# A change to a kernel

A Trainium2 kernel in raw Bass. Each change is traced through the code before it is run; then its result is given, and at the end why.

## The inputs

From the reference program:

~~~python
D_MODEL = 2048
BATCH = 1
SEQ = 256
DEPTH = 2
CHUNK = 64
N_MIXERS = 2
Q_BLOCK = 128
MLA_HEADS = 16
QK_NOPE = 128
QK_ROPE = 64
V_HEAD = 128
Q_LORA = 512
KV_LORA = 512
ROPE_THETA = 10000.0
MLA_QK = QK_NOPE + QK_ROPE
MLA_WIDTH = MLA_HEADS * V_HEAD
MLA_IN = Q_LORA + KV_LORA + QK_ROPE + MLA_WIDTH
ML_HEADS = 8
ML_QK = 128
ML_V = 256
ML_QK_WIDTH = ML_HEADS * ML_QK
ML_WIDTH = ML_HEADS * ML_V
CONV_W = 4
ML_IN = 2 * ML_QK_WIDTH + 2 * ML_WIDTH + 2 * ML_HEADS + ML_WIDTH
ALPHA = (2 * DEPTH) ** 0.25
BETA = (8 * DEPTH) ** -0.25
EPS = 1e-6
DEPTH_2 = 1
HEAD_DIM = 128
N_HEADS_A = D_MODEL // 256
N_KV_A = max(1, N_HEADS_A // 4)
N_HEADS_B = D_MODEL // 256
GRID_W = 64
NA_ROWS = 8
NA_COLS = 16
ROPE_AXIS_DIM = HEAD_DIM // 2
D_FF = -(-(8 * D_MODEL) // (3 * 256)) * 256
NORM_EPS = 1e-6
D_IN = sum(IN_SPLITS)
_drawn_inputs = setup_inputs
def setup_inputs(seed=0):
    out = dict(first_inputs(seed))
    for name, value in second_inputs(seed + 1).items():
        if name != "x":
            out[name + "_2"] = value
    return out
def setup_inputs(seed=0):
    import zlib
    import numpy as np
    out = dict(_drawn_inputs(seed))
    spreads = {}
    factors = {'mla_q_norm': 8.0,
     'mla_kv_norm': 8.0,
     'ml_conv_b': 8.0,
     'ml_head_norm': 8.0,
     'b_ada_2': 3.21,
     'norm1_w_2': 8.0,
     'q_norm_w_2': 8.0,
     'k_norm_w_2': 8.0,
     'nat_rpb_2': 8.0,
     'norm2_w_2': 3.644}
    for name, (base, spread) in spreads.items():
        noise = np.random.default_rng([zlib.crc32(name.encode()), seed]).standard_normal(out[name].shape)
        drawn = base * np.exp(spread * noise) if base else spread * noise
        out[name] = __import__('jax').numpy.asarray(drawn.astype(out[name].dtype))
    for name, factor in factors.items():
        out[name] = (out[name] * factor).astype(out[name].dtype)
    return out
~~~

## The kernel

This version passes the check below. Parts that the changes do not touch are left out, as marked.

~~~python
from contextlib import ExitStack
import concourse.bass as bass
from concourse import mybir
import numpy as np
ALU = mybir.AluOpType
ACT = mybir.ActivationFunctionType
AX_X = mybir.AxisListType.X
F32 = mybir.dt.float32
F32R = mybir.dt.float32r
I32 = mybir.dt.int32
P = 128
SEQ = 256
TOK = SEQ // P
D = 2048
KD = D // P
COLS = 1024
HALF = 512
RING = 4
# ... lines 19 to 26 left out
N_A, N_KV, HD = 8, 2, 128
GRID_W, NA_COLS, REL_R, REL_C = 64, 16, 6, 31
HD_SCALE = float(HD) ** -0.5
D_FF = 5632
KF = D_FF // P
FFN_PASSES = D_FF // HALF
# ... lines 33 to 55 left out
B_KB = B_QB + 16
B_VB = B_KB + 16
B_MERGE = B_VB + 16
B_WO = B_MERGE + 96
B_FFN = B_WO + 32
B_DOWN = B_FFN + 16 * FFN_PASSES
TURN_PLAN = (
    "c:dve z0:act kr:act krt@0:act z1@1:act cT:split8 krT:act qn0@1:act qn1:act qr:act kn0:dve kn1:act qrT:dve "
# ... lines 64 to 73 stand in the diff
SPLIT_BASE = {}
_total = {"act": 0, "dve": 0, "split": 0, "taps": 0, "product": 0}
_group, _last = 1, {0: None, 1: None}
for _entry in TURN_PLAN:
    _name, _who = _entry.split(":")
    _name, _, _at = _name.partition("@")
# ... lines 80 to 85 left out
    FREED[_name] = (_kind, _total[_kind])
# ... lines 87 to 103 left out
ADA_BESIDE = {"z0": 16, "z1": 16, "mo0": 16, "mo1": 16, "mlq": 4, "mlk": 12, "mv0": 14, "mv1": 20, "mo_0": 18,
              "mo_1": 18, "mz0": 6, "mz1": 6, "lo0": 16, "lo1": 14,
              "qa": 16, "kb": 8, "vb": 16, "ga0": 12, "ga1": 12, "gb0": 12, "gb1": 12, "oa0": 4, "ob0": 4, "oa1": 4,
# ... lines 107 to 112 stand in the diff
N_UNITS = sum(ADA_BESIDE.values()) // KD
def two_block_kernel(nc, positions, x, xT, pack, const, gate_b, qk_norm, rpbT, mla_w_in, mla_w_qb, mla_w_kvb,
                     mla_w_out, ml_w_in, ml_w_out, ln_w, ln_b, w_ada, b_ada, w_in, w_oa, w_ob, w_out, w_gate, w_up,
# ... lines 116 to 118 left out
    with ExitStack() as ctx:
        def at(name, kb, shape, dt=F32):
            return nc.alloc_sbuf_tensor_at(name, shape, dt, offset=BASE + int(kb * K))
        def sem(name):
            return ctx.enter_context(nc.semaphore(name))
        raw = at("raw", 0, [P, RING, COLS])
        hi = at("hi", 16, [P, RING, COLS], F32R)
        lo = at("lo", 32, [P, RING, COLS], F32R)
        XH = at("XH", 48, [P, KD, SEQ], F32R)
        XL = at("XL", 64, [P, KD, SEQ], F32R)
        X = at("X", 80, [P, TOK, D])
# ... lines 130 to 164 left out
        qa_tok = at("qa_tok", 128, [P, TOK, N_A, HD])
        yaL = at("yaL", 128, [P, N_A, SEQ], F32R)
        g_row = at("g_row", 136, [P, D])
        qaT = at("qaT", 144, [P, N_A, SEQ])
        yaH = at("yaH", 144, [P, N_A, SEQ], F32R)
        qbT = at("qbT", 152, [P, N_A, SEQ])
        ybH = at("ybH", 152, [P, N_A, SEQ], F32R)
# ... lines 172 to 185 stand in the diff
        xsq = at("xsq", 64, [P, 2 * TOK, COLS])
        g2_row = at("g2_row", 96, [P, D])
        final_row = at("final_row", 56, [P, D])
        tmp = at("tmp", 200, [P, COLS])
        ident = at("ident", 204, [P, P])
# ... lines 191 to 202 left out
        nmax2 = at("nmax2", 206.96875, [P, 32])
        rsum2 = at("rsum2", 207.09375, [P, 32])
        rinv2 = at("rinv2", 207.21875, [P, 32])
# ... lines 206 to 237 left out
        ps = ctx.enter_context(nc.psum_tensor("ps", [P, 8 * HALF], F32))
        w_landed = [sem(f"w_landed{i}") for i in range(RING)]
        hi_ready, lo_ready = sem("hi_ready"), sem("lo_ready")
        block_done = sem("block_done")
        tiles_turned = sem("tiles_turned")
        turn_done = sem("turn_done")
        tile_split = sem("tile_split")
        taps_done = sem("taps_done")
        product_done = sem("product_done")
        freed_sem = {"act": sem("act_freed"), "dve": sem("dve_freed"), "split": tile_split, "taps": taps_done,
                     "product": product_done}
        ada_landed = [sem(f"ada_landed{i}") for i in range(RING)]
        ada_used = sem("ada_used")
        acc_zero = sem("acc_zero")
        bias_landed = [sem(f"bias_landed{i}") for i in range(4)]
        s_dve, s_act = sem("s_dve"), sem("s_act")
        events = {}
        def ev(name):
            if name not in events:
                events[name] = sem("e_" + name)
            return events[name]
# ... lines 259 to 267 stand in the diff
            o = PACK[name][0] + k
            return pk[:, o:o + 1]
        def complete(name):
            if name in BANKS_BEFORE:
                return tiles_turned, BANKS_BEFORE[name] + 4
            return (block_done, LAST_BLOCK[name]) if name in LAST_BLOCK else (turn_done, TURN_COUNT[name])
        def grp(name):
            return GROUP[name] * 4 * HALF
        def T(name, tok, w=COLS):
            g = grp(name) + tok * 2 * HALF
            return ps[:, g:g + w]
        def landed(n, j):
            two = max(0, min(n + 1, B_DOWN) - B_FFN)
            two = (two + RING - 1 - j) // RING if two > 0 else 0
            return 16 * (n // RING + 1 + two)
        def acc_part(u):
            vec, part = u // 4, (u % 4) * HALF
# ... lines 285 to 287 left out
        flat = "p a b -> p (a b)"
# ... lines 289 to 292 left out
        def _(sp):
            def rows(w, k):
                return w[bass.ds(k * P, P), :] if not isinstance(k, int) else w[k * P:(k + 1) * P, :]
            def stream(n0, nb, source):
                first = 0
                if n0 == 0:
                    for j in range(RING):
                        dst, src = source(j, j)
# ... lines 301 to 303 left out
                    first = 1
                with sp.Fori(first, nb // RING) as g:
                    for j in range(RING):
                        dst, src = source(RING * g + j, j)
# ... lines 308 to 373 left out
        def _(pool):
# ... lines 375 to 426 left out
            pool.wait_ge(*complete("gates"))
# ... lines 428 to 441 left out
            for part in range(2):
                load("rel", rel[64 * part:64 * part + 31, :, :], rpbT[:, :, 5:11])
                load("rel", rel[64 * part + 32:64 * part + 63, :, :], rpbT[:, :, 4:10])
            ada_units(11, 12)
# ... lines 446 to 454 stand in the diff
        def _(act):
            own = [0]
            def link(ins):
                own[0] += 1
                ins.then_inc(s_act, 1)
                act.wait_ge(s_act, own[0])
            def hi_block(n, j, count):
                act.wait_ge(w_landed[j], count)
                if not isinstance(n, int) or n >= RING:
                    act.wait_ge(block_done, n - RING + 1)
                nc.scalar.copy(hi[:, j, :], raw[:, j, :]).then_inc(hi_ready, 1)
            def first4(n0):
                for j in range(RING):
                    hi_block(n0 + j, j, landed(n0 + j, j))
            def first3(n0):
                for j in range(RING - 1):
                    hi_block(n0 + j, j, landed(n0 + j, j))
            def fourth(n0):
                hi_block(n0 + 3, 3, landed(n0 + 3, 3))
            def rest(n0, nb, g0=1):
                c0 = landed(n0, 0)
                with act.Fori(g0, nb // RING) as g:
                    for j in range(RING):
                        hi_block(RING * g + (n0 + j), j, 16 * g + c0)
            def rest_blocks(n0, b0, b1, before=lambda b: None):
                for b in range(b0, b1):
                    before(b)
                    hi_block(n0 + b, b % RING, landed(n0 + b, b % RING))
# ... lines 483 to 487 left out
            def each_tok(name, dst, func=None, scale=1.0, width=COLS, src=lambda ap: ap):
                turn(name)
                for tok in range(TOK):
                    if func is not None:
                        ins = nc.scalar.activation(dst(tok), src(T(name, tok, width)), func)
                    elif scale != 1.0:
                        ins = nc.scalar.mul(dst(tok), src(T(name, tok, width)), scale)
                    else:
                        ins = nc.scalar.copy(dst(tok), src(T(name, tok, width)))
                ins.then_inc(freed_sem["act"], 1)
            def whole(name, dst, scale=1.0, width=4 * HALF):
                g = turn(name)
                src = ps[:, g:g + width]
                (nc.scalar.mul(dst, src, scale) if scale != 1.0 else nc.scalar.copy(dst, src)) \
                    .then_inc(freed_sem["act"], 1)
# ... lines 503 to 516 left out
            def half_squares(q, event, scratch, toks=range(TOK)):
                for tok in toks:
                    act.wait_ge(ev(event), 2 * q + tok + 1)
                    nc.scalar.activation(scratch(tok, q), X[:, tok, q * COLS:(q + 1) * COLS], ACT.Square,
                                         accum_out=ss[:, 2 * q + tok:2 * q + tok + 1]).then_inc(ev("x_squares"), 1)
# ... lines 522 to 524 left out
                nc.scalar.mul(h_norm[:, 0, :], X[:, 0, :], ry[:, 0:1]).then_inc(ev("h_normed"), 1)
            def attention(S, units, pr, prT, nm, rs, keys, H):
                for i in range(units + 6):
# ... lines 528 to 534 stand in the diff
                        nc.scalar.copy(prT[:, u % 2, 0:nk], ps[:, b:b + nk]).then_inc(S["copied"], 1)
                    if i < units:
                        u = i
                        nk = keys(u)
# ... lines 539 to 550 stand in the diff
                if q == 0:
                    first4(B_C)
            act.wait_ge(ev("pack"), 16)
# ... lines 554 to 560 left out
            for i in range(4):
                if i >= 2:
                    act.wait_ge(ev("c_squares"), i - 1)
                nc.scalar.activation(tmp[:, (i % 2) * HALF:(i % 2 + 1) * HALF], ps[:, g + i * HALF:g + (i + 1) * HALF],
                                     ACT.Square, accum_out=ss[:, i:i + 1]).then_inc(ev("c_squares"), 1)
            act.wait_ge(ev("small1"), 16)
            nc.scalar.copy(small_hi[:, :, :], small_raw[:, :, :]).then_inc(ev("small_hi"), 1)
# ... lines 568 to 570 left out
            act.wait_ge(*complete("kr"))
            nc.scalar.copy(krf[:, :], ps[0:ROPE, grp("kr"):grp("kr") + SEQ]).then_inc(freed_sem["act"], 1)
# ... lines 573 to 694 left out
            for name, kc0, kc1 in (("biasa", 0, 40), ("biasb", 40, GRID_W)):
# ... lines 696 to 701 left out
                ins.then_inc(freed_sem["act"], 1)
# ... lines 703 to 705 left out
            act.wait_ge(freed_sem["dve"], FREED["ada1"][1])
# ... lines 707 to 715 left out
            each_tok("kva", lambda t: kva_tok[:, t].rearrange(flat), width=HALF)
            rest(B_QB, 16)
            first4(B_KB)
            whole("qb", qbT[:, :, :].rearrange(flat), HD_SCALE)
# ... lines 720 to 740 stand in the diff
            first4(B_WO)
            for name in ("mTa", "mTb"):
                g = grp(name)
# ... lines 744 to 762 left out
            act.wait_ge(freed_sem["dve"], FREED["ada2"][1])
# ... lines 764 to 798 left out
        def _(dve):
# ... lines 800 to 806 left out
            def link(ins):
                after(mark(ins))
            def lo_block(n, j):
                dve.wait_ge(hi_ready, n + 1)
                nc.vector.tensor_tensor(lo[:, j, :], raw[:, j, :], hi[:, j, :].bitcast(F32), ALU.subtract) \
                  .then_inc(lo_ready, 1)
            def ada_block(u, k):
                acc, init = acc_part(u)
                m = 16 * u + k
                if k == 0:
                    dve.wait_ge(bias_landed[init], 16)
                else:
                    dve.wait_ge(ada_used, m)
                dve.wait_ge(ada_landed[m % RING], 16 * (m // RING + 1))
                nc.vector.scalar_tensor_tensor(out=acc, in0=ada_raw[:, m % RING, :], scalar=c_act[:, k:k + 1], in1=acc,
                                               op0=ALU.mult, op1=ALU.add).then_inc(ada_used, 1)
            def first4(n0):
                for j in range(RING):
                    lo_block(n0 + j, j)
            def first3(n0):
                for j in range(RING - 1):
                    lo_block(n0 + j, j)
            def rest(n0, nb, name=None, hooks=(), g0=1):
                if name not in ADA_BESIDE and not hooks:
                    with dve.Fori(g0, nb // RING) as g:
                        for j in range(RING):
                            lo_block(RING * g + (n0 + j), j)
                    return
                rest_blocks(n0, RING, nb, nb, name, hooks)
            def rest_blocks(n0, b0, b1, nb, name=None, hooks=(), before=lambda b: None, beside=None):
                name, start = beside or (name, 0)
                nb -= start
                count = ADA_BESIDE.get(name, 0)
                for b in range(b0, b1):
                    before(b)
                    lo_block(n0 + b, b % RING)
                    done = b - start - RING
                    for m in range(count * done // (nb - RING), count * (done + 1) // (nb - RING)):
                        ada_block((ADA_FIRST[name] + m) // KD, (ADA_FIRST[name] + m) % KD)
                    if done < len(hooks):
                        hooks[done]()
# ... lines 848 to 891 left out
            def last_residual(name, tok):
                if tok == 0:
                    dve.wait_ge(ev(name + "_half"), 1)
# ... lines 895 to 901 left out
                else:
                    free(ins)
                    dve.wait_ge(freed_sem["dve"], FREED[name][1])
# ... lines 905 to 909 left out
            def split_operand(part, event, n0):
                for k, n in ((0, 1), (1, 1), (2, 2), (4, 2), (6, 2)) if part == 0 else ((k, 2) for k in range(8, 16, 2)):
# ... lines 912 to 917 left out
                    nc.vector.tensor_tensor(l, src, h.bitcast(F32), ALU.subtract).then_inc(tile_split, 1)
            def attention(S, units, nm, rs, ri, yt, keys, prepare, gate, H, L):
                inverse = {}
                for i in range(units + 6):
# ... lines 922 to 928 stand in the diff
                          .then_inc(S["maxed"], 1)
                    if 1 <= i <= units:
                        u = i - 1
                        dve.wait_ge(S["exped"], u + 1)
                        mark(nc.vector.reciprocal(ri[:, u:u + 1], rs[:, u:u + 1]))
# ... lines 934 to 940 stand in the diff
                            dve.wait_ge(S["backed"], (u - 4) // 2 + 1)
                        if gate is None:
# ... lines 943 to 947 left out
                                                                 op1=ALU.mult)
                        ins.then_inc(S["scaled"], 1)
# ... lines 950 to 956 stand in the diff
            nc.vector.memset(ones[:, :], 1.0).then_inc(ev("ones"), 1)
            for q in range(4):
                dve.wait_ge(ev("x_hi"), q + 1)
                nc.vector.tensor_tensor(XL[:, 4 * q:4 * q + 4, :], xT_raw[:, 4 * q:4 * q + 4, :],
                                        XH[:, 4 * q:4 * q + 4, :].bitcast(F32), ALU.subtract).then_inc(ev("x_lo"), 1)
# ... lines 962 to 1304 left out
            def rope_heads(x, heads, tok, event):
# ... lines 1306 to 1318 left out
                def sums():
                    mark(nc.vector.tensor_tensor(x0, t[0], t[1], ALU.subtract))
                    nc.vector.tensor_tensor(x1, t[2], t[3], ALU.add).then_inc(ev(event), 1)
# ... lines 1322 to 1324 left out
            def wait_tables():
                dve.wait_ge(ev("tables2"), 64)
                dve.wait_ge(freed_sem["act"], FREED["qa"][1])
            def wait_kva():
                dve.wait_ge(freed_sem["act"], FREED["kva"][1])
# ... lines 1330 to 1335 left out
            rest(B_QB, 16, "qb", [wait_tables] + steps[0:10])
# ... lines 1337 to 1340 left out
            def add_window(c0, c1):
                def do():
                    if c0 == 0:
                        dve.wait_ge(ev("window"), 16)
                        dve.wait_ge(freed_sem["act"], FREED["biasb"][1])
                    v = na_bias[:, c0:c1].rearrange("p c h i -> p c (h i)")
                    mark(nc.vector.tensor_tensor(
# ... lines 1348 to 1371 stand in the diff
                for tok in range(TOK):
                    if tok == 0:
# ... lines 1374 to 1381 stand in the diff
                first3(n0) if n == 3 else first4(n0)
                turn(name)
                q = n // 2
# ... lines 1385 to 1391 stand in the diff
                free(ins)
                if n == 1:
# ... lines 1394 to 1408 left out
            def gated_token(name, q, tok, row, event):
# ... lines 1410 to 1413 left out
                else:
                    free(ins)
                    dve.wait_ge(freed_sem["dve"], FREED[name][1])
                nc.vector.tensor_tensor(xs, xs, tmp[:, :], ALU.add).then_inc(ev(event), 1)
# ... lines 1418 to 1451 left out
            for p in range(FFN_PASSES):
                n0 = B_FFN + 16 * (p + 1)
                nb = 16 if p < FFN_PASSES - 1 else KF
# ... lines 1455 to 1485 left out
        def _(pe):
            mm = nc.tensor.matmul
            def start(name):
                if LAST_IN_GROUP[name] is not None:
                    kind, n = FREED[LAST_IN_GROUP[name]]
                    pe.wait_ge(freed_sem[kind], n)
# ... lines 1492 to 1518 stand in the diff
                    for b in range(b1 - RING, b1):
# ... lines 1520 to 1533 stand in the diff
                        o = g + m * SEQ
                        ins = mm(ps[:, o:o + SEQ], w[:, j, m * P:(m + 1) * P], x(k),
                                 start=first and lead and m % 2 == 0, stop=last and w is lo, skip_group_check=True)
                ins.then_inc(block_done, 1)
            def feature_major(name, n0, nb, H, L, need=None, blocks=None):
                b0, b1 = blocks or (0, RING)
                g = start(name) if b0 == 0 else grp(name)
                for b in range(b0, b1):
                    pe.wait_ge(lo_ready, n0 + b + 1)
# ... lines 1543 to 1545 left out
                if nb > RING and blocks is None:
                    with pe.Fori(1, nb // RING) as gg:
                        for j in range(RING):
                            pe.wait_ge(lo_ready, RING * gg + (n0 + j + 1))
# ... lines 1550 to 1560 left out
            def transposes(name, tiles, waits={}):
                g = start(name)
                for n, (o, src) in enumerate(tiles):
                    if n in waits:
                        pe.wait_ge(*waits[n])
                    ins = nc.tensor.transpose(ps[0:src.shape[1], g + o:g + o + P], src, ident[:, :])
                    if name in BANKS_BEFORE and n % 4 == 3:
                        ins.then_inc(tiles_turned, 1)
                if name not in BANKS_BEFORE:
                    done(ins)
# ... lines 1571 to 1582 left out
            def operand_tiles(src, k0):
                return [(k * SEQ + tok * P, src[:, tok, (k0 + k) * P:(k0 + k + 1) * P])
                        for k in range(8) for tok in range(TOK)]
            def attention(S, units, pr, prT, yt, keys, operands, values):
                for i in range(units + 6):
# ... lines 1588 to 1594 stand in the diff
                        for n, (q, kk) in enumerate(ops):
                            ins = mm(ps[:, b:b + nk], q, kk, start=(n == 0), stop=(n == len(ops) - 1),
                                     skip_group_check=True)
# ... lines 1598 to 1604 stand in the diff
                        for t in range(keys(u) // P):
                            ins = nc.tensor.transpose(ps[:, b + t * P:b + (t + 1) * P], pr[:, u % 3, t * P:(t + 1) * P],
                                                      ident[:, :])
# ... lines 1608 to 1614 stand in the diff
                        n = keys(u) // P
                        for t in range(n):
                            ins = mm(ps[:, b:b + P], prT[:, u % 2, t * P:(t + 1) * P], values(u, t), start=(t == 0),
                                     stop=(t == n - 1), skip_group_check=True)
                        ins.then_inc(S["summed"], 1)
                    if i >= 6 and i % 2 == 0:
                        h = (i - 6) // 2
                        pe.wait_ge(S["scaled"], 2 * h + 2)
# ... lines 1623 to 1629 stand in the diff
            token_major("c", B_C, 16, XH, XL, lambda k: (ev("x_lo"), k // 4 + 1))
            token_major("z0", B_Z, 16, XH, XL)
            small_linear("kr", ROPE, 1)
            g = start("krt")
            pe.wait_ge(ev("ident"), 16)
            pe.wait_ge(freed_sem["act"], FREED["kr"][1])
# ... lines 1636 to 1654 left out
            pe.wait_ge(freed_sem["act"], FREED["v0"][1])
            def mla_operands(u):
                h, blk = u // 2, u % 2
                r0 = (h % 2) * ROPE
                t, nk = slice(blk * P, (blk + 1) * P), P * (1 + blk)
# ... lines 1660 to 1742 left out
            def ada_row(name, units):
                g = start(name)
                pe.wait_ge(ada_used, 16 * units)
                for n in range(4):
                    ins = mm(ps[:, g + n * HALF:g + (n + 1) * HALF], ones[:, :], acc_g[:, n * HALF:(n + 1) * HALF],
                             start=True, stop=True, skip_group_check=True)
                done(ins)
            pe.wait_ge(ev("toep_r"), 1)
            pe.wait_ge(ev("rel_parts"), 1)
            for name, kc0, kc1 in (("biasa", 0, 40), ("biasb", 40, GRID_W)):
                g = start(name)
                for kc in range(kc0, kc1):
                    o = g + (kc - kc0) // 10 * HALF + (kc - kc0) % 10 * N_A * REL_R
                    c0 = GRID_W - 1 - kc
# ... lines 1757 to 1763 left out
            h_tiles = chunks_ready("hTa")
            token_major("qa", B_QA, 16, XH, XL, h_tiles, blocks=(0, 5))
            pe.wait_ge(ev("h_normed"), 3)
            transposes("hTb", operand_tiles(h_norm, 8))
            token_major("qa", B_QA, 16, XH, XL, h_tiles, blocks=(5, 16))
# ... lines 1769 to 1801 stand in the diff
            ada_columns("ada2", 20, lambda: (start("h2Ta"), turn_first("h2Ta", h_norm, h2_ready, first_token)))
            turn_first("h2Ta", h_norm, h2_ready, second_token)
# ... lines 1804 to 1814 left out
            h2_tiles = chunks_ready("h2Ta")
            token_major("ffn0", B_FFN, 16, XH, XL, h2_tiles, blocks=(0, 5))
            pe.wait_ge(ev("h_normed"), 6)
            transposes("h2Tb", operand_tiles(h_norm, 8))
            token_major("ffn0", B_FFN, 16, XH, XL, h2_tiles, blocks=(5, 16))
# ... lines 1820 to 1846 left out
    tok = np.arange(SEQ)
# ... lines 1848 to 1888 left out
~~~

## The check

Each version is built for the chip and then run in the instruction-level simulator with its race detector on. The run must end, and the outputs must be finite and agree with the reference within bounds. A version can fail by a data race, a semaphore race, a deadlock, NaN or inf, wrong values, a read of memory that it has not written, or a refusal by the build. The simulator fills memory that was never written with NaN and refuses most reads of bytes that still belong to an earlier tile. The race detector takes semaphore waits and drains, with what follows from them, as order. Queue order serves between TensorE's matmuls and transposes, except in the row-tile case below; on another engine it does not order a compute instruction's write after an earlier compute instruction's read, whatever the distance. It also counts as data races, when nothing orders them, two engines on one PSUM bank and 32-partition quadrant, reads included; two matmuls from different row tiles of one tiling mode into one bank and quadrant; and two Pool instructions in which different Q7 cores both read or both write the same 16 partitions, the cores being counted from each operand's start partition. A wait on an engine's compute instruction covers its earlier compute instructions. Most reads of SBUF or PSUM bytes last written under another tensor's name are refused, padding included.

## Change 1, to the kernel above

~~~diff
--- before.py
+++ after.py
@@ -64,10 +64,10 @@
     "v0:act v1:act mo0@1:dve mo1:dve "
     "x1Ta@1:split5 mlq:taps8 x1Tb:split4 mlk@1:taps8 mv0:act gates:dve mv1@1:act mo_0:act mo_1:act mz0:act mz1@0:act "
     "yTa:split8 lo0:dve yTb:split8 lo1@1:dve "
-    "biasa:act biasb:act ada1:dve hTa@1:split5 qa:act hTb:split4 kva@1:act qb:act kb:act vb:act g1:act qaT:act kaT:act "
-    "ga0@0:act ga1:act gb0:act gb1:act oa0:dve ob0:dve oa1:dve ob1:dve mTa:split4 wo0:dve mTb:split4 wo1@0:dve "
-    "ada2@1:dve h2Ta:split5 ffn0:product1 h2Tb@0:split4 ffn1@0:product1").split() \
-    + [f"ffn{i}:product1" for i in range(2, FFN_PASSES)] + ["down0:dve", "g2:act", "down1@1:dve"]
+    "biasa:act biasb:act ada1:dve hTa@1:split5 qa:act hTb:split4 kva@1:act qb:act kb:act g1@1:act qaT@1:act kaT@1:act vb@0:act "
+    "ga0@1:act ga1@1:act gb0@1:act gb1:act oa0:dve ob0:dve oa1:dve ob1:dve mTa:split4 wo0:dve mTb:split4 wo1@1:dve "
+    "ada2@0:dve h2Ta:split5 ffn0:product1 h2Tb@1:split4 ffn1@1:product1").split() \
+    + [f"ffn{i}:product1" for i in range(2, FFN_PASSES)] + ["down0:dve", "g2:act", "down1@0:dve"]
 GROUP = {}
 LAST_IN_GROUP = {}
 FREED = {}
@@ -107,6 +107,17 @@
               "ob1": 4, "wo0": 12, "wo1": 12}
 for _p in range(1, 9):
     ADA_BESIDE[f"ffn{_p}"] = 8
+CASTS = {}
+for _slot in range(48):
+    _q, _r = divmod(_slot, 16)
+    if (_q < 2 and _r in (12, 13)) or (_q > 0 and _r in (0, 1)):
+        CASTS[_slot] = ()
+    elif (_q < 2 and _r in (14, 15)) or (_q > 0 and _r in (2, 3)):
+        _b = 16 * (_q + (_r > 3)) + (2 * (_r - 14) if _r > 3 else 2 * _r)
+        CASTS[_slot] = (_b, _b + 1)
+    else:
+        CASTS[_slot] = (_slot + 4,)
+assert [_b for _s in range(48) for _b in CASTS[_s]] == list(range(4, 52))
 ADA_FIRST = {}
 for _name, _n in ADA_BESIDE.items():
     ADA_FIRST[_name] = sum(ADA_BESIDE[_m] for _m in ADA_FIRST)
@@ -172,14 +183,13 @@
         kbT = at("kbT", 160, [P, N_A, SEQ])
         ybL = at("ybL", 160, [P, N_A, SEQ], F32R)
         vb_tok = at("vb_tok", 168, [P, TOK, N_A * HD])
-        sig_a = at("sig_a", 168, [P, TOK, D])
-        sig_b = at("sig_b", 184, [P, TOK, D])
+        sig_a = [at("sig_a0", 104, [P, TOK, COLS]), at("sig_a1", 168, [P, TOK, COLS])]
+        sig_b = [at("sig_b0", 176, [P, TOK, COLS]), at("sig_b1", 184, [P, TOK, COLS])]
         kva_tok = at("kva_tok", 176, [P, TOK, 4, HD])
         kaT = at("kaT", 180, [P, N_KV, SEQ])
         na_bias = at("na_bias", 182, [P, GRID_W, N_A, REL_R])
         prob2 = at("prob2", 194, [P, 3, SEQ])
         probT2 = at("probT2", 197, [P, 2, SEQ])
-        y_tok2 = at("y_tok2", 199, [P, 4, P])
         merged = sig_a
         FH = at("FH", 112, [P, KF, SEQ], F32R)
         FL = at("FL", 156, [P, KF, SEQ], F32R)
@@ -259,9 +269,16 @@
         def att_sems(tag):
             return {n: sem(f"{tag}_{n}") for n in ("scored", "maxed", "exped", "turned", "copied", "summed", "scaled",
                                                    "backed", "hi", "lo")}
-        A1, A3 = att_sems("mla"), att_sems("blk")
-        def bank(S, n):
-            return ((n + 4) % 8 if S is A1 else n) * HALF
+        A1 = att_sems("mla")
+        A3 = {n: sem(f"blk_{n}") for n in ("scored", "maxed", "exped", "normed", "turned", "copied", "summed", "hi",
+                                           "lo")}
+        def bank(n):
+            return (n + 4) % 8 * HALF
+        def score_slot(u):
+            return u % 2 * HALF
+        turn_slot, value_slot = 2 * HALF, 3 * HALF
+        def blk_head(h):
+            return (ybH, ybL, h) if h < N_A else (yaH, yaL, h - N_A)
         M2 = {n: sem(f"ml_{n}") for n in ("prep", "prepc", "st", "bc", "arg", "exp", "w", "pv", "h", "sq", "y",
                                           "hi")}
         def col(name, k):
@@ -446,9 +463,10 @@
             pool.wait_ge(*complete("ada1"))
             init_acc(2, acc_s[:, :, :].rearrange(flat), 3 * D, 2 * D, 3)
             ada_units(12, 15)
-            pool.wait_ge(*complete("g1"))
+            ada_units(15, 20)
+            pool.wait_ge(*complete("mTa"))
             init_acc(3, acc_g[:, :], 5 * D, D, 4)
-            ada_units(15, N_UNITS)
+            ada_units(20, N_UNITS)
             pool.wait_ge(*complete("ffn10"))
             load("final_row", *bcast(final_row[:, :], final_w))
         @block.scalar
@@ -528,7 +546,7 @@
                     if 2 <= i < units + 2:
                         u = i - 2
                         nk = keys(u)
-                        b = bank(S, 3 + u % 2)
+                        b = bank(3 + u % 2)
                         act.wait_ge(S["turned"], u + 1)
                         if u >= 2:
                             act.wait_ge(S["summed"], u - 1)
@@ -539,12 +557,12 @@
                         act.wait_ge(S["maxed"], u + 1)
                         if u >= 3:
                             act.wait_ge(S["turned"], u - 2)
-                        nc.scalar.activation(pr[:, u % 3, 0:nk], ps[:, bank(S, u % 3):bank(S, u % 3) + nk], ACT.Exp,
+                        nc.scalar.activation(pr[:, u % 3, 0:nk], ps[:, bank(u % 3):bank(u % 3) + nk], ACT.Exp,
                                              bias=nm[:, u:u + 1], accum_out=rs[:, u:u + 1]).then_inc(S["exped"], 1)
                     if i >= 6 and i % 2 == 0:
                         h = (i - 6) // 2
                         act.wait_ge(S["backed"], h + 1)
-                        nc.scalar.copy(H(h), ps[:, bank(S, 7):bank(S, 7) + SEQ]).then_inc(S["hi"], 1)
+                        nc.scalar.copy(H(h), ps[:, bank(7):bank(7) + SEQ]).then_inc(S["hi"], 1)
             for q in range(4):
                 act.wait_ge(ev(f"xT{q}"), 16)
                 nc.scalar.copy(XH[:, 4 * q:4 * q + 4, :], xT_raw[:, 4 * q:4 * q + 4, :]).then_inc(ev("x_hi"), 1)
@@ -720,21 +738,60 @@
             rest(B_KB, 16)
             first4(B_VB)
             whole("kb", kbT[:, :, :].rearrange(flat))
-            rest(B_VB, 16)
+            def turned_before(b):
+                if b == 11:
+                    whole("g1", g_row[:, :])
+                if b == 13:
+                    whole("qaT", qaT[:, :, :].rearrange(flat), HD_SCALE)
+                if b == 15:
+                    whole("kaT", kaT[:, :, :].rearrange(flat), width=2 * SEQ)
+            rest_blocks(B_VB, 4, 16, turned_before)
             first3(B_MERGE)
             each_tok("vb", lambda t: vb_tok[:, t, :])
-            whole("g1", g_row[:, :])
-            whole("qaT", qaT[:, :, :].rearrange(flat), HD_SCALE)
-            whole("kaT", kaT[:, :, :].rearrange(flat), width=2 * SEQ)
-            attention(A3, 32, prob2, probT2, nmax2, rsum2, lambda u: SEQ,
-                      lambda h: yaH[:, h, :] if h < N_A else ybH[:, h - N_A, :])
             fourth(B_MERGE)
-            rest(B_MERGE, 16)
-            for n, (name, sig) in enumerate((("ga0", sig_a), ("ga1", sig_a), ("gb0", sig_b), ("gb1", sig_b))):
-                first4(B_MERGE + 16 * (n + 1))
-                c0 = n % 2 * COLS
-                each_tok(name, lambda t: sig[:, t, c0:c0 + COLS], ACT.Sigmoid)
-                rest(B_MERGE + 16 * (n + 1), 16 if n < 3 else 8)
+            def blk_step(i):
+                if i < 32:
+                    act.wait_ge(A3["maxed"], i + 1)
+                    if i >= 3:
+                        act.wait_ge(A3["turned"], i - 2)
+                    o = score_slot(i)
+                    nc.scalar.activation(prob2[:, i % 3, :], ps[:, o:o + SEQ], ACT.Exp, bias=nmax2[:, i:i + 1],
+                                         accum_out=rsum2[:, i:i + 1]).then_inc(A3["exped"], 1)
+                if i >= 3 and i % 2 and i < 34:
+                    h = (i - 3) // 2
+                    act.wait_ge(A3["turned"], 2 * h + 2)
+                    if h:
+                        act.wait_ge(A3["summed"], h)
+                    nc.scalar.copy(probT2[:, :, :].rearrange(flat), ps[:, turn_slot:turn_slot + HALF]) \
+                      .then_inc(A3["copied"], 1)
+                if i >= 4 and i % 2 == 0:
+                    h = (i - 4) // 2
+                    H, _, hh = blk_head(h)
+                    act.wait_ge(A3["summed"], h + 1)
+                    nc.scalar.copy(H[:, hh, :], ps[:, value_slot:value_slot + SEQ]).then_inc(A3["hi"], 1)
+            def gate_half(name, tok, dst):
+                if tok == 0:
+                    act.wait_ge(ev(name + "_half"), 1)
+                    nc.scalar.activation(dst[:, 0, :], T(name, 0), ACT.Sigmoid).then_inc(ev(name + "_freed0"), 1)
+                else:
+                    act.wait_ge(*complete(name))
+                    nc.scalar.activation(dst[:, 1, :], T(name, 1), ACT.Sigmoid).then_inc(freed_sem["act"], 1)
+            for slot in range(48):
+                for b in CASTS[slot]:
+                    hi_block(B_MERGE + b, b % RING, landed(B_MERGE + b, b % RING))
+                if slot < 36:
+                    blk_step(slot)
+                if slot in (14, 16):
+                    gate_half("ga0", (slot - 14) // 2, sig_a[0])
+                if slot in (30, 32):
+                    act.wait_ge(A3["summed"], N_A)
+                    gate_half("ga1", (slot - 30) // 2, sig_a[1])
+            act.wait_ge(A3["lo"], 2 * N_A)
+            each_tok("gb0", lambda t: sig_b[0][:, t, :], ACT.Sigmoid)
+            rest(B_MERGE + 48, 16)
+            first4(B_MERGE + 64)
+            each_tok("gb1", lambda t: sig_b[1][:, t, :], ACT.Sigmoid)
+            rest(B_MERGE + 64, 8)
             for n in range(3):
                 first4(B_MERGE + 72 + 8 * n)
                 rest(B_MERGE + 72 + 8 * n, 8)
@@ -922,7 +979,7 @@
                     if i < units:
                         u = i
                         nk = keys(u)
-                        b = bank(S, u % 3)
+                        b = bank(u % 3)
                         dve.wait_ge(S["scored"], u + 1)
                         prepare(u, b, nk)
                         nc.vector.tensor_reduce(nm[:, u:u + 1], ps[:, b:b + nk], AX_X, ALU.max, negate=True) \
@@ -934,7 +991,7 @@
                         inverse[u] = own[0]
                     if 4 <= i < units + 4:
                         u = i - 4
-                        b = bank(S, 5 + u % 2)
+                        b = bank(5 + u % 2)
                         after(inverse[u])
                         dve.wait_ge(S["summed"], u + 1)
                         if u >= 4:
@@ -950,7 +1007,7 @@
                     if i >= 7 and i % 2 == 1:
                         h = (i - 7) // 2
                         dve.wait_ge(S["hi"], h + 1)
-                        nc.vector.tensor_tensor(L(h), ps[:, bank(S, 7):bank(S, 7) + SEQ], H(h).bitcast(F32),
+                        nc.vector.tensor_tensor(L(h), ps[:, bank(7):bank(7) + SEQ], H(h).bitcast(F32),
                                                 ALU.subtract) \
                           .then_inc(S["lo"], 1)
             skip = lambda: None
@@ -1348,24 +1405,43 @@
                         v, v, window[:, c0:c1].unsqueeze(2).broadcast_to([P, c1 - c0, N_A * REL_R]), ALU.add))
                 return do
             rest(B_VB, 16, "vb", steps[22:] + [add_window(16 * i, 16 * i + 16) for i in range(4)])
-            first3(B_MERGE)
+            first4(B_MERGE)
             after(own[0])
-            dve.wait_ge(ev("qk_roped"), 4)
-            def add_bias(u, b, nk):
-                if u >= 16:
-                    h, blk = (u - 16) // 2, u % 2
-                    i0 = 2 - 2 * blk
-                    v = ps[:, b:b + SEQ].rearrange("p (r c) -> p r c", r=4)
-                    link(nc.vector.tensor_tensor(v, v, na_bias[:, :, h, i0:i0 + 4].rearrange("p c r -> p r c"),
-                                                 ALU.add))
-            attention(A3, 32, nmax2, rsum2, rinv2, y_tok2, lambda u: SEQ, add_bias, None,
-                      lambda h: yaH[:, h, :] if h < N_A else ybH[:, h - N_A, :],
-                      lambda h: yaL[:, h, :] if h < N_A else ybL[:, h - N_A, :])
-            lo_block(B_MERGE + 3, 3)
-            rest(B_MERGE, 16, "ga0")
-            for n, name in enumerate(("ga1", "gb0", "gb1")):
-                first4(B_MERGE + 16 * (n + 1))
-                rest(B_MERGE + 16 * (n + 1), 16, name)
+            def add_bias(u, b):
+                h, blk = u // 2, u % 2
+                i0 = 2 - 2 * blk
+                v = ps[:, b:b + SEQ].rearrange("p (r c) -> p r c", r=4)
+                link(nc.vector.tensor_tensor(v, v, na_bias[:, :, h, i0:i0 + 4].rearrange("p c r -> p r c"), ALU.add))
+            def blk_maximum(i):
+                if i >= 5 and i % 2:
+                    h = (i - 5) // 2
+                    H, L, hh = blk_head(h)
+                    dve.wait_ge(A3["hi"], h + 1)
+                    nc.vector.tensor_tensor(L[:, hh, :], ps[:, value_slot:value_slot + SEQ],
+                                            H[:, hh, :].bitcast(F32), ALU.subtract).then_inc(A3["lo"], 1)
+                if i < 32:
+                    o = score_slot(i)
+                    dve.wait_ge(A3["scored"], i + 1)
+                    if i < 16:
+                        add_bias(i, o)
+                    nc.vector.tensor_reduce(nmax2[:, i:i + 1], ps[:, o:o + SEQ], AX_X, ALU.max, negate=True) \
+                      .then_inc(A3["maxed"], 1)
+            def blk_divide(i):
+                if i < 32:
+                    dve.wait_ge(A3["exped"], i + 1)
+                    link(nc.vector.reciprocal(rinv2[:, i:i + 1], rsum2[:, i:i + 1]))
+                    nc.vector.tensor_scalar(prob2[:, i % 3, :], prob2[:, i % 3, :], rinv2[:, i:i + 1], None,
+                                            ALU.mult).then_inc(A3["normed"], 1)
+            for slot in range(48):
+                name, r = ("ga0", "ga1", "gb0")[slot // 16], slot % 16
+                if slot < 36:
+                    blk_maximum(slot)
+                for b in CASTS[slot]:
+                    lo_block(B_MERGE + b, b % RING)
+                for m in range(ADA_BESIDE[name] * r // 16, ADA_BESIDE[name] * (r + 1) // 16):
+                    ada_block((ADA_FIRST[name] + m) // KD, (ADA_FIRST[name] + m) % KD)
+                blk_divide(slot)
+            rest(B_MERGE + 48, 16, "gb1")
             first4(B_MERGE + 64)
             rest(B_MERGE + 64, 8, "oa0")
             def merge_columns(name, q, first_tok):
@@ -1374,8 +1450,8 @@
                         after(first_tok)
                     else:
                         dve.wait_ge(freed_sem["dve"], FREED[name][1])
-                    m = merged[:, tok, q * COLS:(q + 1) * COLS]
-                    nc.vector.tensor_tensor(m, m, sig_b[:, tok, q * COLS:(q + 1) * COLS], ALU.add) \
+                    m = merged[q][:, tok, :]
+                    nc.vector.tensor_tensor(m, m, sig_b[q][:, tok, :], ALU.add) \
                       .then_inc(ev("merged"), 1)
             for n, name in enumerate(("oa0", "ob0", "oa1", "ob1")):
                 n0 = B_MERGE + 72 + 8 * n
@@ -1385,7 +1461,7 @@
                 sig = (sig_a, sig_b)[n % 2]
                 dve.wait_ge(freed_sem["act"], FREED[("ga", "gb")[n % 2] + str(q)][1])
                 for tok in range(TOK):
-                    v = sig[:, tok, q * COLS:(q + 1) * COLS]
+                    v = sig[q][:, tok, :]
                     ins = nc.vector.tensor_tensor(v, v, T(name, tok), ALU.mult)
                     if tok == 0:
                         first_tok = mark(ins)
@@ -1492,27 +1568,27 @@
                 return grp(name)
             def done(ins):
                 ins.then_inc(turn_done, 1)
+            def token_part(g, n_rows, H, L, b, tok, per_block=1, sub=0, cs=None):
+                k = b * per_block + sub
+                xh, xl = (m[:, k, tok * P:(tok + 1) * P] for m in (H, L))
+                for x, w, first in ((xh, hi, k == 0), (xh, lo, False), (xl, hi, False)):
+                    for c in cs or range(COLS // per_block // HALF):
+                        o = g + (2 * tok + c) * HALF
+                        c0 = (sub + c) * HALF
+                        ins = mm(ps[:, o:o + HALF], x, w[:, b % RING, c0:c0 + HALF], start=first,
+                                 stop=(k == n_rows - 1 and x is xl), skip_group_check=True)
+                return ins
             def token_major(name, n0, nb, H, L, need=None, width=COLS, per_block=1, blocks=None,
                             then=lambda b: None, half_done=False):
                 b0, b1 = blocks or (0, nb)
                 g = start(name) if b0 == 0 else grp(name)
-                def part(b, sub, tok, cs=None):
-                    k = b * per_block + sub
-                    xh, xl = (m[:, k, tok * P:(tok + 1) * P] for m in (H, L))
-                    for x, w, first in ((xh, hi, k == 0), (xh, lo, False), (xl, hi, False)):
-                        for c in cs or range(COLS // per_block // HALF):
-                            o = g + (2 * tok + c) * HALF
-                            c0 = (sub + c) * HALF
-                            ins = mm(ps[:, o:o + HALF], x, w[:, b % RING, c0:c0 + HALF], start=first,
-                                     stop=(k == nb * per_block - 1 and x is xl), skip_group_check=True)
-                    return ins
                 for b in range(b0, b1 - RING if half_done else b1):
                     pe.wait_ge(lo_ready, n0 + b + 1)
                     for sub in range(per_block):
                         if need is not None:
                             pe.wait_ge(*need(b * per_block + sub))
                         for tok in range(TOK):
-                            ins = part(b, sub, tok)
+                            ins = token_part(g, nb * per_block, H, L, b, tok, per_block, sub)
                     ins.then_inc(block_done, 1)
                     then(b)
                 if half_done:
@@ -1520,14 +1596,15 @@
                         pe.wait_ge(lo_ready, n0 + b + 1)
                         if need is not None:
                             pe.wait_ge(*need(b))
-                        ins = part(b, 0, 0)
+                        ins = token_part(g, nb, H, L, b, 0)
                     ins.then_inc(ev(name + "_half"), 1)
                     if half_done == "quarters":
                         for b in range(b1 - RING, b1):
-                            ins = part(b, 0, 1, (0,))
+                            ins = token_part(g, nb, H, L, b, 1, cs=(0,))
                         ins.then_inc(ev(name + "_three"), 1)
                     for b in range(b1 - RING, b1):
-                        part(b, 0, 1, (1,) if half_done == "quarters" else None).then_inc(block_done, 1)
+                        token_part(g, nb, H, L, b, 1, cs=(1,) if half_done == "quarters" else None) \
+                            .then_inc(block_done, 1)
             def feature_block(g, k, j, H, L, first, last):
                 for m in range(8):
                     for w, x, lead in ((hi, H, True), (hi, L, False), (lo, H, False)):
@@ -1588,7 +1665,7 @@
                     if i < units:
                         u = i
                         nk = keys(u)
-                        b = bank(S, u % 3)
+                        b = bank(u % 3)
                         if u >= 3:
                             pe.wait_ge(S["exped"], u - 2)
                         ops = operands(u)
@@ -1598,7 +1675,7 @@
                         ins.then_inc(S["scored"], 1)
                     if 2 <= i < units + 2:
                         u = i - 2
-                        b = bank(S, 3 + u % 2)
+                        b = bank(3 + u % 2)
                         pe.wait_ge(S["exped"], u + 1)
                         if u >= 2:
                             pe.wait_ge(S["copied"], u - 1)
@@ -1608,7 +1685,7 @@
                         ins.then_inc(S["turned"], 1)
                     if 3 <= i < units + 3:
                         u = i - 3
-                        b = bank(S, 5 + u % 2)
+                        b = bank(5 + u % 2)
                         pe.wait_ge(S["copied"], u + 1)
                         if u >= 2:
                             pe.wait_ge(S["scaled"], u - 1)
@@ -1623,7 +1700,7 @@
                         if h >= 1:
                             pe.wait_ge(S["lo"], h)
                         for tok in range(TOK):
-                            ins = nc.tensor.transpose(ps[:, bank(S, 7) + tok * P:bank(S, 7) + (tok + 1) * P],
+                            ins = nc.tensor.transpose(ps[:, bank(7) + tok * P:bank(7) + (tok + 1) * P],
                                                       yt[:, (2 * h + tok) % 4, :], ident[:, :])
                         ins.then_inc(S["backed"], 1)
             pe.wait_ge(ev("ones"), 1)
@@ -1769,33 +1846,90 @@
             token_major("kva", B_KVA, 8, XH, XL, per_block=2)
             feature_major("qb", B_QB, 16, XH, XL)
             feature_major("kb", B_KB, 16, XH, XL)
-            token_major("vb", B_VB, 16, XH, XL)
-            pe.wait_ge(ev("qk_roped"), 4)
-            ada_row("g1", 12)
-            transposes("qaT", [(h * SEQ + tok * P, qa_tok[:, tok, h, :]) for h in range(N_A) for tok in range(TOK)])
-            transposes("kaT", [(h * SEQ + tok * P, kva_tok[:, tok, h, :]) for h in range(N_KV) for tok in range(TOK)])
-            pe.wait_ge(freed_sem["act"], FREED["kaT"][1])
-            def blk_operands(u):
-                h, blk = (u % 16) // 2, u % 2
-                t = slice(blk * P, (blk + 1) * P)
-                if u < 16:
-                    return [(qaT[:, h, t], kaT[:, h // (N_A // N_KV), :])]
-                return [(qbT[:, h, t], kbT[:, h, :])]
-            def blk_values(u, t):
-                h = (u % 16) // 2
-                return kva_tok[:, t, N_KV + h // (N_A // N_KV), :] if u < 16 else vb_tok[:, t, h * HD:(h + 1) * HD]
-            attention(A3, 32, prob2, probT2, y_tok2, lambda u: SEQ, blk_operands, blk_values)
-            pe.wait_ge(A3["lo"], 16)
-            for n, name in enumerate(("ga0", "ga1", "gb0", "gb1")):
-                token_major(name, B_MERGE + 16 * n, 16, XH, XL)
+            def vb_after(b):
+                if b == 6:
+                    ada_row("g1", 12)
+                if b == 9:
+                    pe.wait_ge(ev("qk_roped"), 2)
+                    transposes("qaT", [(h * SEQ + tok * P, qa_tok[:, tok, h, :]) for h in range(N_A)
+                                       for tok in range(TOK)])
+                if b == 11:
+                    pe.wait_ge(ev("qk_roped"), 4)
+                    transposes("kaT", [(h * SEQ + tok * P, kva_tok[:, tok, h, :]) for h in range(N_KV)
+                                       for tok in range(TOK)])
+            token_major("vb", B_VB, 16, XH, XL, then=vb_after)
+            def blk_step(i):
+                if i == 0:
+                    pe.wait_ge(freed_sem["act"], FREED["vb"][1])
+                if i < 32:
+                    h, t = (i % 16) // 2, slice(i % 2 * P, (i % 2 + 1) * P)
+                    q, k = (qbT[:, h, t], kbT[:, h, :]) if i < 16 else (qaT[:, h, t], kaT[:, h // (N_A // N_KV), :])
+                    if i >= 2:
+                        pe.wait_ge(A3["exped"], i - 1)
+                    o = score_slot(i)
+                    mm(ps[:, o:o + SEQ], q, k, start=True, stop=True, skip_group_check=True).then_inc(A3["scored"], 1)
+                if i >= 4 and i % 2 == 0:
+                    h = (i - 4) // 2
+                    pe.wait_ge(A3["copied"], h + 1)
+                    if h >= 1:
+                        pe.wait_ge(A3["lo"], h)
+                    o = value_slot
+                    for t in range(TOK):
+                        v = vb_tok[:, t, h * HD:(h + 1) * HD] if h < N_A \
+                            else kva_tok[:, t, N_KV + (h - N_A) // (N_A // N_KV), :]
+                        ins = mm(ps[:, o:o + SEQ], v, probT2[:, t, :], start=(t == 0), stop=(t == TOK - 1),
+                                 skip_group_check=True)
+                    ins.then_inc(A3["summed"], 1)
+                if 2 <= i < 34:
+                    u = i - 2
+                    pe.wait_ge(A3["normed"], u + 1)
+                    if u >= 2 and u % 2 == 0:
+                        pe.wait_ge(A3["copied"], u // 2)
+                    for t in range(TOK):
+                        o = turn_slot + t * SEQ + u % 2 * P
+                        ins = nc.tensor.transpose(ps[:, o:o + P], prob2[:, u % 3, t * P:(t + 1) * P], ident[:, :])
+                    ins.then_inc(A3["turned"], 1)
+            def gate_slot(slot):
+                q, r = divmod(slot, 16)
+                name, n0 = ("ga0", "ga1", "gb0")[q], B_MERGE + 16 * q
+                g = grp(name)
+                if not ((q < 2 and r >= 12) or (q > 0 and r < 4)):
+                    pe.wait_ge(lo_ready, n0 + r + 1)
+                    for tok in range(TOK):
+                        ins = token_part(g, 16, XH, XL, r, tok)
+                    ins.then_inc(block_done, 1)
+                    return
+                base = 12 if r >= 12 else 0
+                tok, pair = divmod(r - base, 2)
+                for b in (base + 2 * pair, base + 2 * pair + 1):
+                    if tok == 0:
+                        pe.wait_ge(lo_ready, n0 + b + 1)
+                    if b == 0:
+                        last = ("ga0", "ga1")[q - 1]
+                        if tok == 0:
+                            pe.wait_ge(ev(last + "_freed0"), 1)
+                        else:
+                            pe.wait_ge(freed_sem["act"], FREED[last][1])
+                    ins = token_part(g, 16, XH, XL, b, tok)
+                    if tok:
+                        ins.then_inc(block_done, 1)
+                    elif b == 15:
+                        ins.then_inc(ev(name + "_half"), 1)
+            start("ga0")
+            for slot in range(48):
+                gate_slot(slot)
+                if slot < 36:
+                    blk_step(slot)
+            pe.wait_ge(A3["lo"], 2 * N_A)
+            token_major("gb1", B_MERGE + 48, 16, XH, XL)
             for n, name in enumerate(("oa0", "ob0", "oa1", "ob1")):
                 token_major(name, B_MERGE + 64 + 8 * n, 8, *((yaH, yaL) if n % 2 == 0 else (ybH, ybL)))
             pe.wait_ge(ev("merged"), 2)
-            transposes("mTa", operand_tiles(merged, 0))
+            transposes("mTa", operand_tiles(merged[0], 0))
             m_tiles = lambda k: (tile_split, SPLIT_BASE["mTa"] + k // 2 + 1)
             token_major("wo0", B_WO, 16, XH, XL, m_tiles, blocks=(0, 5))
             pe.wait_ge(ev("merged"), 4)
-            transposes("mTb", operand_tiles(merged, 8))
+            transposes("mTb", operand_tiles(merged[1], 0))
             token_major("wo0", B_WO, 16, XH, XL, m_tiles, blocks=(5, 16))
             token_major("wo1", B_WO + 16, 16, XH, XL, half_done=True)
             h2_ready = [(ev("h_normed"), 4), (ev("h_normed"), 5)]
~~~

### Trace

1. Hunks in order.
   - TURN_PLAN: groups and order of g1, qaT, kaT, vb, the gates and later turns.
   - CASTS: 48 slots covering blocks 4..51.
   - SBUF: sig_a and sig_b become lists of two [P, TOK, COLS] tensors at 104/168 and 176/184; y_tok2 goes; `merged = sig_a` stays.
   - Semaphores: A3 gets "normed" and loses "scaled" and "backed"; bank() loses S; score, turn and value slots are added.
   - Pool: units 15..19 come before the acc_g init, which now waits for mTa.
   - ACT: g1, qaT and kaT are evacuated inside vb's casts; blk_step and gate_half are interleaved over 48 slots.
   - DVE: blk_maximum, blk_divide, casts and ada blocks are interleaved; merge and product index `[q]`.
   - PE: token_part, vb_after, blk_step and gate_slot; mTa and mTb transpose `merged[0]` and `merged[1]`.

2. CASTS. Slots 0..11 give 4..15, slots 12 and 13 give nothing, slot 14 gives 16,17, slot 15 gives 18,19. Slots 16 and 17 give nothing, slot 18 gives `16*1 + 2*2` = 20,21, slot 19 gives 22,23, slot 20 gives 24. Slot 47 gives 51. The list is 4..51, so the assert holds.

3. Ring progress. The ACT cast of block 16 in slot 14 waits for block_done through block 12. The PE finishes block 12 in slot 14 (tok 1, pair 0) after waiting for lo_ready of blocks 12..15, cast in slots 8..11. Block 17 waits for block 13, from the same PE slot. In slot 18 the PE runs tok 1 of blocks 0 and 1 of ga1, which frees 20 and 21. No cycle arises here.

4. Can ga1 overwrite ga0 before it is read? The PE takes block 0 of ga1 in slot 16 after `pe.wait_ge(ev(last + "_freed0"), 1)`, which ACT raises in slot 14 from ga0_half, itself raised in PE slot 13. Tok 1 in slot 18 waits for FREED["ga0"], raised by ACT in slot 16 after `complete("ga0")`. Tok 0 and tok 1 use separate bank pairs, so ACT reading tok 0 does not meet the PE writing tok 1. This closes.

5. Attention banks. Group 0 holds banks 0..3: scores in 0/1, turns in 2, values in 3; gates ga0, ga1 and gb0 have `@1`, banks 4..7. Score i waits for exped i-1, so unit i-2 has left the bank. The exp of i waits for maxed, after the DVE read. Transposes of unit 2 wait for copied 1, the ACT copy of head 0. ACT copies head h after turned 2h+2. The value bank for head 1 waits for lo 1, and the DVE's lo waits for hi. In slot 4 the PE sums head 0 on copied 1, given by ACT in slot 3, which needs turned 2 from PE slot 3. In slot 35 the DVE gives lo 16. All waits find their producer.

6. prob2 and probT2. ACT overwrites prob2 slot i%3 after turned i-2, covering unit i-3. The DVE normalises in place after exped, and the PE transposes after normed. probT2 is rewritten for head h after summed h. These close.

7. Head storage. Heads 0..7 are the B set: H(h) overwrites qbT[h], whose scores 2h and 2h+1 precede summed h+1. ybL overwrites kbT[h] after hi. The A set does the same over qaT and qa_tok, already turned. sig_a[1] at 168..176 covers vb_tok, guarded by `act.wait_ge(A3["summed"], N_A)`. sig_b[0] at 176..184 covers kva_tok, kaT and the start of na_bias, guarded by lo 16. Whoever else owns 104..112 is in lines left out; g1's completion is waited for by ACT before sig_a[0] is written, and the acc_g init is delayed to mTa, the last read of sig_a[0].

8. Ada counts. Turns through lo1 sum to 192, so ada_row g1 (16*12) is satisfied before vb. Through wo1 the sum is 320, so units 20 and up begin at ffn1. Pool's units 15..19 need nothing from acc_g. This closes.

9. Turn order. ACT evacuates kb, g1, qaT, kaT, vb, matching the plan's act counts. The PE issues g1 after block 6, qaT after 9, kaT after 11; ACT waits for them before blocks 11, 13 and 15, whose ring conditions need only PE blocks up to 7, 9 and 11. No cycle.

10. Merge operands. `sig_a` is now `[at("sig_a0", 104, [P, TOK, COLS]), at("sig_a1", 168, [P, TOK, COLS])]`, so `merged[1]` has 1024 columns per token. The DVE writes `merged[q][:, tok, :]`, which fits. Does the PE index within it? The call is `transposes("mTb", operand_tiles(merged[1], 8))`. operand_tiles is unchanged: `src[:, tok, (k0 + k) * P:(k0 + k + 1) * P]` for k in 0..7. With k0 = 8 and k = 0 the slice is 1024:1152 of a dimension of size 1024; with k = 7 it is 1920:2048. Every one of the 16 tiles lies wholly past the end. The old tensor was D = 2048 wide, where the 8 was right. The call for mTa, `operand_tiles(merged[0], 0)`, reads 0:1024 and is in range.

11. Is there a reading under which this is harmless? If the slice were taken unclamped, tok 0 would read sig_a1's tok 1 half, and tok 1 would run from 168+8 = 176 KiB into sig_b0, bytes written under another name. If clamped, the operand is empty. The Trainium skill says an access past a tensor's row runs into whatever is allocated after it in the partition (the SBUF page). None of these gives the merged columns 1024..2047.

12. Weighing. The slot schedule, the PSUM sharing and the new SBUF overlays close on the printed lines. The certain fault is the second merge transpose, out of bounds on every schedule and already present as the instruction is formed. Whether the slicing itself or the run reports it, it is an access outside the tensor; a builder refusal is the nearest alternative label. The forecast is an out-of-bounds access at mTb.

Verdict before the run: it reads memory that it has not written, or goes out of bounds (chance of passing: 3 in 100).

### Result

The version passed the check. It also gave the right result on a Trainium2 chip.

## Why change 1 passed

A near version deadlocked:

~~~text
DeadlockException: Deadlock detected!
simulate(): machine quiescent with 42 timeline(s) still parked — deadlock:
  core 0 I-16239: parked on SemWait { wait: SyncWait { sync_type: semaphore, id: 112, ant_name: Some("act_freed"), wait_mode: sem_ge_imm, wait_value: Some(25), wait_reg: None }, receive_overhead_ns: 29 }
  core 0 I-162
~~~

From that version to this one:

~~~diff
--- before.py
+++ after.py
@@ -65,5 +65,5 @@
     "x1Ta@1:split5 mlq:taps8 x1Tb:split4 mlk@1:taps8 mv0:act gates:dve mv1@1:act mo_0:act mo_1:act mz0:act mz1@0:act "
     "yTa:split8 lo0:dve yTb:split8 lo1@1:dve "
-    "biasa:act biasb:act ada1:dve hTa@1:split5 qa:act hTb:split4 kva@1:act qb:act kb:act vb:act g1:act qaT@1:act kaT@1:act "
+    "biasa:act biasb:act ada1:dve hTa@1:split5 qa:act hTb:split4 kva@1:act qb:act kb:act g1@1:act qaT@1:act kaT@1:act vb@0:act "
     "ga0@1:act ga1@1:act gb0@1:act gb1:act oa0:dve ob0:dve oa1:dve ob1:dve mTa:split4 wo0:dve mTb:split4 wo1@1:dve "
     "ada2@0:dve h2Ta:split5 ffn0:product1 h2Tb@1:split4 ffn1@1:product1").split() \
~~~

The delicate place is the single counter `act_freed`. `start` waits for the count that TURN_PLAN gives the group's previous turn, so the plan must list ACT's evacuations in the order ACT makes them. That rule comes from the code.

`turned_before` now evacuates g1, qaT and kaT before blocks 11, 13 and 15 of vb, and `each_tok("vb", ...)` follows. The plan agrees: `g1@1:act qaT@1:act kaT@1:act vb@0:act`. Counted from the printed entries, kb is 23, then g1 24, qaT 25, kaT 26 and vb 27. PE's `start("qaT")` therefore asks for 24, which g1's copy supplies. FREED["vb"] is 27, so the score matmuls in group 0 wait for the real vb evacuation.

The near version differs only in listing vb first, giving vb 24, g1 25, qaT 26 and kaT 27. `start("qaT")` then needs 25 while g1's copy gives 24. ACT's next increment is qaT's own evacuation, which waits for PE to make that turn: a cycle.

The message names `act_freed` with wait value 25 but no engine. In the near version's plan 25 is exactly the value that `start("qaT")` waits for, and the swapped order is the sole difference. The mTb transposes are in range: `operand_tiles(merged[1], 0)`.

The trace in hindsight. Step 10 went wrong. It quoted `transposes("mTb", operand_tiles(merged[1], 8))`, but the added line reads `transposes("mTb", operand_tiles(merged[1], 0))`; the 8 belongs to the removed line with `merged`. With k0 = 0 and k up to 7 the slices cover 0:1024, exactly the COLS width. Reading the plus line against the minus line would have shown that both the tensor and the index changed. Step 11 and the verdict in step 12 rest on the misquote, and the passing version has no such fault.

Step 9 reached the place that matters and noted that ACT's order matches the plan. It set down no FREED values and did not quote the `start` wait on LAST_IN_GROUP, so it did not show why the order is necessary. The counts 24, 25, 26 and 27 follow from the printed plan.

To carry over. When turns sharing one freed-counter are issued in a new order, recompute each turn's planned count and compare it with the order of the evacuating increments. When a tensor is split in two, take the slice offsets from the added line itself.
